# A change to a kernel

A Trainium2 kernel in raw Bass. Each change is traced through the code before it is run; then its result is given, and at the end why.

## The inputs

From the reference program:

~~~python
D_MODEL = 1024
BATCH = 1
SEQ = 256
DEPTH = 2
D_MIX = D_MODEL
ATT_HEADS = 8
ATT_HD = 64
D_ATT = ATT_HEADS * ATT_HD
D_CONV = 256
CONV_GROUPS = 4
CONV_K = 31
D_RNN = 256
RNN_BLOCKS = 4
RNN_BD = D_RNN // RNN_BLOCKS
RNN_CONV_K = 4
RG_C = 8.0
Q_BLOCK = 128
EPS = 1e-6
Q0, Q1 = 0, D_ATT
K0, K1 = Q1, Q1 + D_ATT
V0, V1 = K1, K1 + D_ATT
F0, F1 = V1, V1 + ATT_HEADS
C0, C1 = F1, F1 + 2 * D_CONV
R0, R1 = C1, C1 + D_RNN
G0, G1 = R1, R1 + D_RNN
N_IN = G1
PEER_HEADS = 8
N_KEYS = 128
N_EXPERTS = N_KEYS * N_KEYS
D_KEY = 256
D_HALF = D_KEY // 2
TOPK = 16
TOK_CHUNK = 128
GRID_W = 64
CTX_LEN = 256
N_EVEN = (DEPTH + 1) // 2
N_ODD = DEPTH // 2
MIX_WIDTH = D_MODEL
DA_HEADS = 4
DA_DK = 64
DA_DV = 2 * DA_DK
MLA_HEADS = 4
MLA_NOPE = 128
MLA_ROPE = 64
MLA_V = 128
MLA_Q_LORA = 256
MLA_KV_LORA = 128
EV_IN = 3 * DA_HEADS * 2 * DA_DK + MLA_Q_LORA + MLA_KV_LORA + MLA_ROPE
NA_HEADS = 16
NA_DH = 64
NA_KH = 8
NA_KW = 16
D_FF = -(-8 * D_MODEL // (3 * 256)) * 256
def setup_inputs(seed=0):
    out = dict(first_inputs(seed))
    for name, value in second_inputs(seed + 1).items():
        if name != "x":
            out[name + "_2"] = value
    return out
def setup_inputs(seed=0):
    import zlib
    import numpy as np
    out = dict(_drawn_inputs(seed))
    spreads = {}
    factors = {'norm1_g': 4.226,
     'conv_dw_b': 3.557,
     'conv_ln_g': 5.264,
     'conv_ln_b': 5.631,
     'rg_b_r': 8.0,
     'rg_b_i': 8.0,
     'norm2_g': 4.131,
     'final_g': 5.522,
     'norm_mix_g_2': 3.751,
     'da_q_g_2': 7.094,
     'da_k_g_2': 8.0,
     'da_lq1_2': 64.0,
     'da_lk1_2': 64.0,
     'da_lq2_2': 8.0,
     'da_lk2_2': 8.0,
     'da_out_g_2': 3.143,
     'mla_q_a_g_2': 8.0,
     'mla_kv_a_g_2': 8.0,
     'mla_q_g_2': 8.0,
     'mla_k_g_2': 8.0,
     'mla_kr_g_2': 8.0,
     'na_q_g_2': 8.0,
     'na_k_g_2': 8.0,
     'na_rpb_2': 7.107}
    for name, (base, spread) in spreads.items():
        noise = np.random.default_rng([zlib.crc32(name.encode()), seed]).standard_normal(out[name].shape)
        drawn = base * np.exp(spread * noise) if base else spread * noise
        out[name] = __import__('jax').numpy.asarray(drawn.astype(out[name].dtype))
    for name, factor in factors.items():
        out[name] = (out[name] * factor).astype(out[name].dtype)
    return out
~~~

## The kernel

This version passes the check below. Parts that the changes do not touch are left out, as marked.

~~~python
import math
from contextlib import ExitStack
import numpy as np
import concourse.bass as bass
from concourse import mybir
F32 = mybir.dt.float32
F32R = mybir.dt.float32r
BF16 = mybir.dt.bfloat16
U32 = mybir.dt.uint32
ALU = mybir.AluOpType
ACT = mybir.ActivationFunctionType
AXX = mybir.AxisListType.X
P = 128
D = 1024
C = D // P
T = 256
T2 = 2 * T
# ... lines 18 to 26 left out
LEAD = 3
# ... lines 28 to 51 left out
SB = [MOD0, MOD0 + PROJ[0] + N_OUT + N_FIN + N_FOUT]
# ... lines 53 to 61 left out
for _name, _w in ([(f"{n}{l}", w) for l in range(L) for n, w in (
# ... lines 63 to 65 left out
        [("gfin", C), ("cc", 2 * C), ("daq", 1), ("dak", 1), ("lq", 2), ("lk", 2), ("dao", 1),
         ("mqa", 2), ("mkva", 1), ("mqn", 1), ("mqr", 1), ("mk", 1), ("mkr", 1), ("naq", 1), ("nak", 1),
# ... lines 68 to 110 left out
def constants(i):
# ... lines 112 to 155 left out
    put("nak", twice(i["na_k_g_2"][0]))
# ... lines 157 to 207 left out
def build(nc, wts, mod_d, cst_d, keys_d, mla_d, bias_d, x_d, ctx_d, out_d, stop_after=None):
    ctx = ExitStack()
    with ctx:
# ... lines 211 to 213 left out
        def S(name):
            if name not in sems:
                sems[name] = ctx.enter_context(nc.semaphore(name))
            return sems[name]
        X = sb("X", [P, C, T2])
# ... lines 219 to 222 left out
        sb("HR_room", [P, 2, C, T2])
        HR = nc.alloc_sbuf_tensor_at("HR", [P, 2, C, T2], F32R, offset=at_hr)
        HA = nc.alloc_sbuf_tensor_at("HA", [P, 2 * C * T2], F32, offset=at_hr)
        Hh, Hl = HR[:, 0], HR[:, 1]
        NAR = 24976
        at_arena = nc.sbuf_base
        arena = sb("arena", [P, NAR])
        FR = nc.alloc_sbuf_tensor_at("FR", [P, 2, 2 * MVF, T2], F32R, offset=at_arena + 4 * 12288)
# ... lines 231 to 236 left out
        col = sb("col", [P, 112])
        rt8, rr8 = col[:, 32:40], col[:, 40:48]
        grt8, grr8 = ([col[:, a + 8 * i:a + 8 * i + 8] for i in range(2)] for a in (70, 92))
        csp = sb("csp", [P, C, 32])
        modv = [sb(f"modv{l}", [P, N_MOD, 2]) for l in range(L)]
        bank = [ctx.enter_context(nc.psum_tensor(f"bank{i}", [P, 512], F32)) for i in range(8)]
        XS = slice(T, T2)
        def k(name, a=0, b=None):
            at, w = CONST[name]
            return K[:, at + a:at + (w if b is None else b)]
# ... lines 247 to 273 left out
        hi0 = top[0]
# ... lines 275 to 282 left out
        assert top[0] <= hi0
# ... lines 284 to 300 left out
        oh0 = top[0]
        ohb = half(2 * 8 * 16 * 16)
        cand, cand2 = area(16, NCAND, at=oh0), area(NCAND)
        shifts, place, shiftu = area(3, 2 * P, at=oh0), area(2 * P), area(3, 2 * P)
        shiftu = shiftu.bitcast(U32)
        assert top[0] <= oh0 + 8 * 16 * 16
        top[0] = oh0
        Aoh = [half(BT * P).rearrange("p (a b c) -> p a b c", b=P, c=2) for _ in range(2)]
        iotar = half(2 * P).rearrange("p (a b) -> p a b", b=2)
        i12u, ciu = i12.bitcast(U32), ci.bitcast(U32)
        rankb = area(2 * P, at=qs0).bitcast(BF16).rearrange("p (a b) -> p a b", a=2)
        keyd = area(2 * P).bitcast(BF16).rearrange("p (a b c) -> p a b c", a=16, c=2)
        iota16 = area(16).bitcast(BF16).rearrange("p (a c) -> p a c", c=2)
        assert top[0] <= g0
        raw, vda = area(12, T2, at=0), area(4, 512)
        raw2, vml = area(12, T2), area(4, 512)
        sqg = [area(2, T2) for _ in range(2)]
        top[0] = hi0
        sq2 = area(C, T2)
        gA, gF = area(C, 2), area(C, 2)
        mix2 = sq2
        HA4 = HA[:, :].rearrange("p (a c t) -> p a c t", a=2, c=C)
        mslot = [HA4[:, i // 2, 4 * (i % 2):4 * (i % 2) + 4, 0:T] for i in range(MSLOT)]
        mstage = [X[:, 2 * i:2 * i + 2, 0:T] for i in range(2)]
        def macc(b):
            return bank[7 if b < MODS[1][0] else 2 if b < MODS[2][0] else 5]
        def mturn(b):
            return bank[4 if b < MODS[1][0] else 3 if b < MODS[2][0] else 6]
        mlaw = area(24 * P, at=hi0).rearrange("p (a b) -> p a b", b=P)
        top[0] = hi0 + C * T2 + 4 * C
        AT = [area(4, P) for _ in range(2)]
        sqd = [area(T2) for _ in range(2)]
        rtmp = [sqd[0][:, i * T:(i + 1) * T] for i in range(2)]
        grt32, grr32 = area(32), area(32)
        assert top[0] <= NAR
        Pb = sqg
        hid, sg = area(KF, T2, at=0), [area(T2) for _ in range(2)]
# ... lines 338 to 343 stand in the diff
        G_MLA, G_DA, G_NA = 11, 19, 23
        MLA_AT = (1, 3, 5, 7, 8, 9, 10, 11)
        ROPE_AT = (0, 1, 2, 3, 4, 5, 6, 7, 8, 10, 11, 12, 13)
        MIX = (((0, 1), (2, 3), (4, 5), (6,), (7,)), ((0, 1), (2, 3), (4, 5, 6), (7,)))
        MIX_AT = ((28, 29, 30, 31, 33), (41, 49, 61, 65))
        OUT_RES = 4 * C
        SPLITS = {}
        _n = 0
        for name_, pieces in (("n1.0", 4), ("m0", 4), ("n2.0", 4), ("n1.1", 4), ("m1", 4), ("n2.1", 4),
                              ("c0", 8), ("a0", 8), ("m2", 5), ("f0", 16), ("a1", 16), ("m3", 4), ("f1", 8)):
            SPLITS[name_] = (_n, _n + pieces)
            _n += pieces
        MIX_PARTS = ((6, 7), (0, 1, 2), (3,), (4, 5))
        OUT_ORDER = [c for p in MIX_PARTS for c in p]
        MULS, _n = {}, 0
        for name_ in ("n1.0", "n2.0", "n1.1", "n2.1", "c0", "a0", "f0", "a1", "f1"):
            MULS[name_] = (_n, _n + SPLITS[name_][1] - SPLITS[name_][0])
            _n = MULS[name_][1]
        def squares_of(name):
            if name[0] == "n":
                return sq1
            return {"fin": mixT, "c0": sq2[:, :, 0:T], "a0": sq2[:, :, XS], "f1": sq2[:, :, 0:T]}.get(name, sq2)
        NORMS = ["n1.0", "n2.0", "n1.1", "n2.1", "c0", "fin", "a0", "f0", "a1", "f1"]
        def spread_bank(name):
            return bank[5 if name == "fin" else 4]
        def pieces_of(name):
            if name in ("c0", "a0", "f1"):
                return [(c, 0 if name == "c0" else 1) for c in range(C)]
            if name == "a1":
                return [(c, s_) for s_ in (1, 0) for c in range(C)]
            return [(c, s_) for c in range(C) for s_ in (0, 1)]
        def blocks_of(name):
            return 4 if name in ("f0", "a1") else 2
        ident = k("ident")
        one2, half2 = k("ones", 0, 2), k("half").rearrange("p (a b) -> p a b", b=64)[:, :, 0]
        rope_tiles = [raw[:, i, :] for i in (0, 1, 2, 3, 4, 5, 6, 7, 11)] + [raw2[:, 2 * h + 1, :] for h in range(4)]
# ... lines 380 to 406 left out
        def _(pe):
            def mm(out, lhsT, rhs, first, last):
                return nc.tensor.matmul(out, lhsT, rhs, start=first, stop=last)
# ... lines 410 to 448 left out
            def value_tile(i, j, tts, first, ready=None):
                w = high(i)
                xs = [slice(first + tt * P, first + (tt + 1) * P) for tt in range(tts)]
# ... lines 452 to 491 left out
            mm(bank[6][:, 0:2], k("ones"), col[:, 60:62], True, True).then_inc(S("lam_mm"), 1)
            for l in range(L):
# ... lines 494 to 538 left out
                def head_scores(h):
                    po, hc, b = slice(64 * (h % 2), 64 * (h % 2) + 64), h // 2, bank[4 + h % 2]
                    if h >= 2:
                        pe.wait_ge(S("att_sc"), HEADS * l + h - 1)
                    mm(b[:, 0:P], qT[po, hc, 0:P], kT[po, hc, 0:P], True, True)
                    mm(b[:, P:3 * P], qT[po, hc, P:T], kT[po, hc, :], True, True).then_inc(S("att_mm"), 1)
                head_scores(0)
                for h in range(HEADS + 2):
# ... lines 547 to 550 left out
                    if h >= 2:
                        g = h - 2
                        po, hc = slice(64 * (g % 2), 64 * (g % 2) + 64), g // 2
# ... lines 554 to 557 left out
                        mm(yb[po, 0:T], vtok[:, 0, g * HD:(g + 1) * HD], PT[g % 2][:, 0:T], True, False)
                        mm(yb[po, P:T], vtok[:, 1, g * HD:(g + 1) * HD], PT[g % 2][:, T:3 * P], False, True)\
# ... lines 560 to 688 left out
            def group_sum(j, first, srcs, ones_, width):
                pe.wait_ge(S("gn_sq"), j + 1)
                if j - first >= 4:
                    pe.wait_ge(S("gn_out"), j - 3)
# ... lines 693 to 706 left out
            def rope_turn(r_):
                if r_ >= 9:
                    pe.wait_ge(S("gn_out"), G_MLA + r_ - 8)
# ... lines 710 to 724 left out
            for l in range(L):
                b1 = SB[l]
                b2 = b1 + PROJ[l]
                b3 = b2 + N_OUT
                b4 = b3 + N_FIN
                xs = slice(0, T2) if l == 0 else XS
                w_ = T2 if l == 0 else T
# ... lines 732 to 739 left out
                if l == 0:
                    for i in range(16):
                        if i < 12:
                            if i >= 4:
                                pe.wait_ge(S("pj_ev"), i - 3)
                            feature_tile(b1 + i, bank[i % 4][:, :], *Hw, ready=None if i else lambda c: SPLITS["a0"][0] + c + 1)
                        else:
                            value_tile(b1 + i, i - 12, 4, 0, lambda tt: pe.wait_ge(S("pj_ev"), 9 + tt))
                        j = i - 3
                        if 0 <= j < 11:
                            group_sum(j, 0, 2 if j == 8 else 1, k("half") if j < 8 else k("ones"), T2)
                    pe.wait_ge(S("mla_in"), 16)
                    pe.wait_ge(S("gn_out"), 11)
                    for o in range(16):
# ... lines 754 to 769 left out
                        if o - 3 in MLA_AT:
                            j = MLA_AT.index(o - 3)
                            pe.wait_ge(S("gn_out"), G_MLA + j)
# ... lines 773 to 776 left out
                    pe.wait_ge(S("gn_out"), G_DA)
                    pe.wait_ge(S("rope_out"), len(rope_tiles))
                    def scores(n):
                        hh, qt = n // 4, n % 4
                        nk = 2 * P if qt < 2 else T2
                        qsl = slice(qt * P, (qt + 1) * P)
# ... lines 783 to 785 left out
                        if hh < 4:
                            for i in range(2):
                                po = slice(64 * i, 64 * i + 64)
                                m = mm(bank[sb_ + i][:, 0:nk], raw[po, hh, qsl], raw[po, 4 + hh, 0:nk], True, True)
# ... lines 790 to 793 left out
                        m.then_inc(S("u_mm"), 1)
                    scores(0)
                    for n in range(34):
                        if n + 1 < 32:
                            scores(n + 1)
                        if n >= 2:
                            g = n - 2
                            hh, qt = g // 4, g % 4
                            if hh >= 2 and qt == 0:
                                pe.wait_ge(S("o_ev"), hh - 1)
                            vals = vda if hh < 4 else vml
                            apply_unit(g, 2 if qt < 2 else 4, bank[6 + hh % 2][:, qt * P:(qt + 1) * P],
                                       lambda i, vals=vals, h=hh % 4: vals[:, i, h * P:(h + 1) * P])
                        if 1 <= n <= 32:
                            transpose_unit(n - 1, 2 if (n - 1) % 4 < 2 else 4)
                        if 18 <= n < 22:
                            h = n - 18
                            pe.wait_ge(S("u_exp"), 15)
                            token_sum(G_DA + h, bank[1][:, 8 * h:8 * h + 8], sqd[h % 2].unsqueeze(1), 1)
                        if 24 <= n < 28:
                            h = n - 24
                            pe.wait_ge(S("u_exp"), 16)
                            if h >= 2:
                                pe.wait_ge(S("gn_out"), G_DA + h - 1)
                            token_spread(8 + h, bank[3 - 2 * (h % 2)], grr32[:, 8 * h:8 * h + 8])
                    pe.wait_ge(S("gn_out"), G_NA)
                else:
                    for i in range(24):
                        if 4 <= i < 16:
                            pe.wait_ge(S("pj_ev"), 32 + i - 3)
                        if i < 8:
                            feature_tile(b1 + i, bank[i % 4][:, 0:T], *Hx, ready=None if i else lambda c: SPLITS["a1"][0] + c + 1)
                        elif i < 16:
                            if i == 8:
                                pe.wait_ge(S("h_out"), SPLITS["a1"][1])
                            feature_tile(b1 + i, bank[i % 4][:, :], *Hw)
                        else:
                            value_tile(b1 + i, i % 4, 4, 0, lambda tt, i=i: pe.wait_ge(S("pj_ev"), 32 + i - 3 + tt))
# ... lines 832 to 838 stand in the diff
                        h, qt = (n - 32) // 2, n % 2
# ... lines 840 to 847 stand in the diff
                            scores(n + 1)
                        if n >= 34:
                            g = n - 2
                            h, qt = (g - 32) // 2, g % 2
                            hc = h // 2
                            po = slice(64 * (h % 2), 64 * (h % 2) + 64)
                            if hc >= 2 and h % 2 == 0 and qt == 0:
                                pe.wait_ge(S("o_ev"), 8 + hc - 1)
                            apply_unit(g, 4, bank[6 + hc % 2][po, qt * P:(qt + 1) * P],
                                       lambda i, h=h: vN[:, i, h * HD:(h + 1) * HD])
                        if n == 33:
                            keep_clock(6, bank[1])
                        if 33 <= n <= 64:
                            transpose_unit(n - 1, 4)
                Hf = (Hh[:, :, xs], Hl[:, :, xs])
                for m_ in range(C):
                    if m_ >= 4:
                        pe.wait_ge(S("res_ev"), 2 * C * l + m_ - 3)
                    feature_tile(b2 + m_, bank[m_ % 4][:, 0:w_], *Hf,
                                 ready=None if m_ else lambda c: SPLITS[f"m{2 + l}"][0] + 1 + [c in p for p in MIX[l]].index(True))
                    if m_ >= 2:
                        norm_sums(f"f{l}", m_ - 2, 1)
                if l:
                    keep_clock(4, bank[4])
                norm_sums(f"f{l}", C - 2, 2)
                if l:
                    keep_clock(3, bank[4])
                norm_spread(f"f{l}")
                keep_clock(8, bank[0])
                for m_ in range(KF):
                    if m_ >= 2:
                        pe.wait_ge(S("hid"), KF * l + m_ - 1)
                    for g in range(2):
                        feature_tile(b3 + 2 * m_ + g, bank[2 * (m_ % 2) + g][:, 0:w_], *Hf,
                                     ready=None if m_ or g else lambda c: SPLITS[f"f{l}"][0] + (2 - l) * (c + 1))
                for half in range(2):
                    for j in range(KF // 2):
# ... lines 885 to 904 left out
        def _(act):
# ... lines 906 to 914 left out
            def hi(upto, it=0):
                while hi_next[0] <= min(upto, (NTILES if stop_after is None else stop_after) - 1):
# ... lines 917 to 919 left out
                    nc.scalar.copy(Wh[:, i % SPL], ring[:, i % RAW]).then_inc(S("hi_done"), 1)
                    hi_next[0] += 1
            def split_high(name, srcs):
                for n, (o, x_) in enumerate(srcs):
                    if name[0] != "m":
                        act.wait_ge(S("h_mul"), MULS[name][0] + n + 1)
                    nc.scalar.copy(o, x_).then_inc(S("h_hi"), 1)
            def value_evac(group, out, tt, tts, tile, sem):
# ... lines 928 to 931 left out
                nc.scalar.copy(out, bank[tt][:, :]).then_inc(S(sem), 1)
# ... lines 933 to 935 left out
            hi(LEAD - 1)
            def mod_evac(l, b):
                act.wait_ge(S("mod_mm"), 4 * (MODB * l + b + 1))
                after(act, S("mod_tp"), MODB * l + b - 1)
                nc.scalar.copy(mstage[b % 2], macc(b)[:, :].rearrange("p (a b) -> p a b", a=2)).then_inc(S("mod_ev"), 1)
            for _i in range(2):
                nc.scalar.copy(col[:, 90 + _i:91 + _i], eps[:, :]).then_inc(S("h_ev"), 1)
            act.wait_ge(S("lam_mm"), 1)
            nc.scalar.activation(col[:, 62:64], bank[6][:, 0:2], ACT.Exp).then_inc(S("lam_exp"), 1)
            act.wait_ge(S("x_in"), 16)
            for l in range(L):
# ... lines 947 to 953 left out
                def evac(i, out, src, func=ACT.Copy, scale=1.0):
                    act.wait_ge(S("tile_done"), l * N1 + i + 1)
                    nc.scalar.activation(out, src, func, scale=scale).then_inc(S("proj_ev"), 1)
                    hi(l * N1 + i + LEAD)
                for i in range(16):
                    b = bank[i % 4][:, 0:T]
                    if i < 2:
                        evac(i, cvA[:, i, :], b)
                        if i == 1:
# ... lines 963 to 965 left out
                            nc.scalar.activation(col[:, 2:4], col[:, 0:2], ACT.Exp, scale=-1.0).then_inc(S("lamexp"), 1)
# ... lines 967 to 995 left out
                for n in range(4):
# ... lines 997 to 1001 left out
                    hi(l * N1 + 16 + n + LEAD)
# ... lines 1003 to 1005 left out
                def mix_high(p):
                    cs = MIX_PARTS[p]
                    nc.scalar.copy(Hh[:, cs[0]:cs[-1] + 1, XS], mixT[:, cs[0]:cs[-1] + 1, :]).then_inc(S("h_hi"), 1)
                for h in range(HEADS + 2):
                    if h < HEADS:
# ... lines 1011 to 1013 left out
                        nm = col[:, 8 + 2 * (h % 2):10 + 2 * (h % 2)]
                        sm = col[:, 12 + 2 * (h % 2):14 + 2 * (h % 2)]
# ... lines 1016 to 1021 left out
                    if 1 <= h <= HEADS:
# ... lines 1023 to 1026 left out
                        nc.scalar.copy(PT[g % 2][:, :], bank[6 + g % 2][:, 0:3 * P]).then_inc(S("pt_ev"), 1)
                    if h >= 2:
                        g = h - 2
                        if g % 2:
                            act.wait_ge(S("pv_mm"), HEADS * l + g + 1)
                            nc.scalar.copy(mixT[:, g // 2, :], bank[(g // 2) % 2][:, 0:T]).then_inc(S("y_ev"), 1)
# ... lines 1033 to 1052 left out
                for m_ in range(N_OUT + 1):
                    if m_ < N_OUT:
                        act.wait_ge(S("tile_done"), l * N1 + N_IN + m_ + 1)
                        hi(l * N1 + N_IN + m_ + LEAD)
# ... lines 1057 to 1062 left out
                for j in range(N_WQ):
# ... lines 1064 to 1068 left out
                    nc.scalar.copy(qs[j % 2][:, :], bank[j % 2][:, 0:T]).then_inc(S("qs_ev"), 1)
                    hi(l * N1 + N_IN + N_OUT + j + LEAD)
                p0 = l * N1 + N_IN + N_OUT + N_WQ
                for pi, (kind, q, qb) in enumerate(PHASES):
                    base = p0 + pi * EQ
                    following = PHASES[pi + 1] if pi + 1 < len(PHASES) else (None, 0, None)
                    def h_high(s, it, q, base):
                        act.wait_ge(S("tile_done"), base + s - MV + 1 + R * it)
                        act.wait_ge(S("setup"), 1)
                        nc.scalar.copy(Hh[:, s % MV, 0:T], GH[q % 2][:, bass.ds(it * R + s, 1), :]
# ... lines 1079 to 1084 left out
                    if kind == "v":
                        def body(it, q=q, base=base):
                            for s in range(R):
# ... lines 1088 to 1090 left out
                                hi_next[0] = base + s + LEAD
                                hi(base + s + LEAD, it)
                        steps(act, EQ // R, False, body, True)
                        hi_next[0] = base + EQ + LEAD
# ... lines 1095 to 1097 left out
                    def body(it, q=q, base=base):
                        for s in range(R):
# ... lines 1100 to 1108 left out
                            hi_next[0] = base + s + LEAD
                            hi(base + s + LEAD, it)
                    steps(act, EQ // R, False, body, True)
                    hi_next[0] = base + EQ + LEAD
# ... lines 1113 to 1116 left out
                for half in range(2):
                    nc.scalar.copy(acc[:, half, 0, :], bank[4 + half][:, :]).then_inc(S("acc_first"), 1)
# ... lines 1119 to 1138 left out
            def mix_high(l, p):
                cs = MIX[l][p]
                xs_ = slice(0, T2) if l == 0 else XS
                nc.scalar.copy(Hh[:, cs[0]:cs[-1] + 1, xs_], mix2[:, cs[0]:cs[-1] + 1, xs_]).then_inc(S("h_hi"), 1)
            def unit_out(n, nk):
# ... lines 1144 to 1146 left out
                nc.scalar.copy(AT[n % 2][:, 0:nk, :], bank[4 + n % 2][:, 0:nk * P].rearrange("p (a b) -> p a b", b=P))\
                    .then_inc(S("u_ptev"), 1)
            def norm_shift(l, name, sh):
                for n, (c, s_) in enumerate(pieces_of(name)):
                    act.wait_ge(S("h_mul"), MULS[name][0] + n + 1)
                    xs = slice(s_ * T, (s_ + 1) * T)
                    nc.scalar.activation(Hh[:, c, xs], sq2[:, c, xs], ACT.Identity, bias=modv[l][:, sh * C + c, s_:s_ + 1])\
                        .then_inc(S("h_hi"), 1)
            for l in range(L):
                b1 = SB[l]
                b2 = b1 + PROJ[l]
                b3 = b2 + N_OUT
                w_ = T2 if l == 0 else T
                xs = slice(0, T2) if l == 0 else XS
# ... lines 1161 to 1171 left out
                if l == 0:
                    srcs = [[raw[:, i, :]] for i in range(8)] + [[raw[:, 8, :], raw[:, 9, :]], [raw[:, 10, :]], [raw[:, 11, :]]]
                    counts = [64] * 8 + [256, 128, 64]
                    for i in range(16):
                        if i < 15:
                            act.wait_ge(S("tile_done"), b1 + i + 1)
                        if i < 12:
                            nc.scalar.copy(raw[:, i, :], bank[i % 4][:, :]).then_inc(S("pj_ev"), 1)
                        elif i == 15:
                            for tt in range(4):
                                value_evac(2, vda[:, tt, :], tt, 4, b1 + 15, "pj_ev")
                        if 1 <= i < 12:
                            act.wait_ge(S("pj_ev"), i + 1)
                            squares(i - 1, srcs[i - 1], T2)
                        if 0 <= i - 3 < 11:
                            group_root(i - 3, 0, counts[i - 3], T2)
                        hi(b1 + i + LEAD)
                    for o in range(16):
# ... lines 1190 to 1193 left out
                        if o < 12:
                            nc.scalar.copy(raw2[:, o, :], bank[o % 4][:, :]).then_inc(S("pj_ev"), 1)
                        else:
                            nc.scalar.copy(vml[:, :, (o - 12) * P:(o - 11) * P],
                                           bank[o % 4][:, :].rearrange("p (a b) -> p a b", a=4)).then_inc(S("pj_ev"), 1)
                        if o in MLA_AT:
                            j = MLA_AT.index(o)
                            act.wait_ge(S("pj_ev"), 16 + o + 1)
                            squares(G_MLA + j, [raw2[:, 2 * j, :], raw2[:, 2 * j + 1, :]] if j < 4 else [raw2[:, 4 + j, :]], T2)
                    for n in range(34):
                        if n < 32:
                            hh, qt = n // 4, n % 4
                            nk = 2 * P if qt < 2 else T2
# ... lines 1207 to 1210 left out
                            for i in range(2 if hh < 4 else 1):
                                m = nc.scalar.activation(Pb[n % 2][:, i, 0:nk], bank[2 * (n % 2) + i][:, 0:nk], ACT.Exp,
                                                         bias=col[:, a0 + i:a0 + i + 1],
                                                         accum_out=col[:, a0 + 2 + i:a0 + 3 + i])
                            m.then_inc(S("u_exp"), 1)
                        if 1 <= n <= 32:
                            unit_out(n - 1, 2 if (n - 1) % 4 < 2 else 4)
                        if n >= 2:
                            g = n - 2
                            if g % 4 == 3:
                                act.wait_ge(S("u_pv"), g + 1)
                                nc.scalar.copy(mix2[:, g // 4, :], bank[6 + (g // 4) % 2][:, :]).then_inc(S("o_ev"), 1)
                        if 17 <= n < 21:
                            h = n - 17
                            act.wait_ge(S("o_ev"), h + 1)
                            if h >= 2:
                                act.wait_ge(S("gn_ss"), G_DA + h - 1)
                            nc.scalar.activation(sqd[h % 2], mix2[:, h, :], ACT.Square).then_inc(S("gn_sq"), 1)
                        if n == 22:
                            act.wait_ge(S("gn_ss"), G_DA + 4)
                            nc.scalar.activation(grt32, bank[1][:, 0:32], ACT.Sqrt, bias=eps[:, :], scale=1.0 / P)\
                                .then_inc(S("gn_rt"), 4)
                        if n in MIX_AT[0]:
                            p = MIX_AT[0].index(n)
                            act.wait_ge(S("gn_out"), G_DA + min(4, MIX[0][p][-1] + 1))
                            act.wait_ge(S("o_ev"), MIX[0][p][-1] + 1)
                            mix_high(0, p)
                else:
                    for i in range(24):
                        if i < 16 or i % 4 < 3:
                            act.wait_ge(S("tile_done"), b1 + i + 1)
                        if i < 8:
                            nc.scalar.copy(qN[:, i, :], bank[i % 4][:, 0:T]).then_inc(S("pj_ev"), 1)
                        elif i < 16:
                            nc.scalar.copy(kN[:, i - 8, :], bank[i % 4][:, :]).then_inc(S("pj_ev"), 1)
                        elif i % 4 == 3:
                            for tt in range(4):
                                value_evac(i // 4 - 1, vN[:, tt, (i // 4 - 4) * 512:(i // 4 - 3) * 512], tt, 4, b1 + i, "pj_ev")
                        if 1 <= i < 17:
                            j = i - 1
                            act.wait_ge(S("pj_ev"), 32 + i)
                            squares(G_NA + j, [qN[:, j, :] if j < 8 else kN[:, j - 8, :]], T if j < 8 else T2)
# ... lines 1253 to 1258 stand in the diff
                            act.wait_ge(S("u_pt"), n - 1)
                            a0 = 24 + 4 * (n % 2)
                            nc.scalar.activation(Pb[n % 2][:, 0, :], Pb[n % 2][:, 1, :], ACT.Exp, bias=col[:, a0:a0 + 1],
                                                 accum_out=col[:, a0 + 2:a0 + 3]).then_inc(S("u_exp"), 1)
                        if 33 <= n <= 64:
                            unit_out(n - 1, 4)
                        if n >= 34:
                            g = n - 2
                            if g % 4 == 3:
                                hc = (g - 32) // 4
                                act.wait_ge(S("u_pv"), g + 1)
                                nc.scalar.copy(mix2[:, hc, XS], bank[6 + hc % 2][:, 0:T]).then_inc(S("o_ev"), 1)
                        if n in MIX_AT[1]:
                            p = MIX_AT[1].index(n)
                            act.wait_ge(S("o_ev"), 8 + MIX[1][p][-1] + 1)
                            mix_high(1, p)
                for m_ in range(C + 1):
                    if m_ < C:
                        act.wait_ge(S("tile_done"), b2 + m_ + 1)
                        hi(b2 + m_ + LEAD)
                    if m_ >= 1:
                        act.wait_ge(S("res_ev"), 2 * C * l + m_)
                        norm_square(f"f{l}", X[:, :, xs], m_ - 1, 1)
                norm_root(f"f{l}")
                norm_shift(l, f"f{l}", 3)
                def hid_high(n):
                    j, b = n % (KF // 2), 2 * (n % MVF)
                    nc.scalar.copy(Fh[:, b:b + 2, 0:w_], hid[:, 2 * j:2 * j + 2, 0:w_]).then_inc(S("mv_hi"), 1)
                for m_ in range(KF):
                    act.wait_ge(S("tile_done"), b3 + 2 * m_ + 1)
                    if m_ >= 2:
                        act.wait_ge(S("hid"), KF * l + m_ - 1)
                    nc.scalar.activation(sg[m_ % 2][:, 0:w_], bank[2 * (m_ % 2)][:, 0:w_], ACT.Silu).then_inc(S("silu"), 1)
                    hi(b3 + 2 * m_ + LEAD)
                    act.wait_ge(S("tile_done"), b3 + 2 * m_ + 2)
                    hi(b3 + 2 * m_ + 1 + LEAD)
# ... lines 1295 to 1297 left out
                hi(b4 + LEAD)
                for n in range(KF):
# ... lines 1300 to 1304 left out
                    hi(b4 + n + 1 + LEAD)
# ... lines 1306 to 1310 left out
        def _(dve):
# ... lines 1312 to 1325 left out
            def lo(upto, it=0):
                while lo_next[0] <= min(upto, (NTILES if stop_after is None else stop_after) - 1):
                    i = lo_next[0]
                    if any(a <= i < b for a, b in POOL_TILES):
                        lo_next[0] += 1
                        continue
                    if any(i == b for _, b in POOL_TILES):
                        dve.wait_ge(S("lo_done"), i)
                    dve.wait_ge(S("hi_done"), i + 1 + R * it)
                    v.tensor_tensor(Wl[:, i % SPL], ring[:, i % RAW], Wh[:, i % SPL], ALU.subtract).then_inc(S("lo_done"), 1)
                    lo_next[0] += 1
            def split_low(name, srcs):
                for n, (o, x_, h_) in enumerate(srcs):
                    dve.wait_ge(S("h_hi"), SPLITS[name][0] + n + 1)
                    v.tensor_tensor(o, x_, h_, ALU.subtract).then_inc(S("h_out"), 1)
# ... lines 1341 to 1346 left out
            def norm_split(name, x, gains):
                norm_inverse(name)
                for p in range(5):
# ... lines 1350 to 1354 left out
                    if p >= 1:
                        c = 2 * (p - 1)
                        dve.wait_ge(S("h_hi"), SPLITS[name][0] + p)
                        v.tensor_tensor(Hl[:, c:c + 2, XS], sq1[:, c:c + 2, :], Hh[:, c:c + 2, XS], ALU.subtract)\
# ... lines 1359 to 1373 left out
            seq(v.tensor_tensor(col[:, 60:62], k("lq"), k("lk"), ALU.mult))
            dve.nop().then_inc(S("lam_prod"), 1)
            for a, name, scale in ((64, "daq", 0.125), (65, "mqn", 192 ** -0.5), (66, "mqr", 192 ** -0.5),
                                   (67, "naq", 0.125), (68, "dao", 1.0 - LAM_INIT)):
                seq(v.tensor_scalar(col[:, a:a + 1], k(name), scale, None, ALU.mult))
            lo(LEAD - 1)
            dve.wait_ge(S("lam_exp"), 1)
            seq(v.tensor_tensor(nlam[:, :], col[:, 62:63], col[:, 63:64], ALU.subtract))
            seq(v.tensor_scalar(nlam[:, :], nlam[:, :], LAM_INIT, None, ALU.add))
            for l in range(L):
# ... lines 1384 to 1387 left out
                v.scalar_tensor_tensor(out=col[:, 0:2], in0=lam, scalar=-1.0, in1=lam, op0=ALU.mult, op1=ALU.max).then_inc(S("lam_abs"), 1)
# ... lines 1389 to 1392 left out
                lo(t0 + 1 + LEAD)
# ... lines 1394 to 1396 left out
                lo(t0 + 2 + LEAD)
# ... lines 1398 to 1404 left out
                lo(t0 + 3 + LEAD)
                dve.wait_ge(S("lamexp"), l + 1)
                log1p(col[:, 2:4], col[:, 4:6], col[:, 6:8], col[:, 16:18])
                seq(v.tensor_scalar(col[:, 18:20], lam, -1.0, 0.0, ALU.mult, ALU.max))
                seq(v.scalar_tensor_tensor(out=col[:, 18:20], in0=col[:, 16:18], scalar=2.0, in1=col[:, 18:20],
                                           op0=ALU.mult, op1=ALU.add))
                seq(v.tensor_scalar(col[:, 20:22], col[:, 18:20], -8.0, None, ALU.mult))
                dve.wait_ge(S("proj_ev"), N_EV * l + 4)
                seq(v.tensor_tensor(ypad[:, :, TAPS - 1:], cvA[:, :, :], cvG[:, :, :], ALU.mult))
                lo(t0 + 5 + LEAD)
# ... lines 1415 to 1441 left out
                for i in range(6):
                    lo(lo_next[0])
                    taps(2 + 2 * i, 4 + 2 * i)
                dve.wait_ge(S("rg_ev"), 2 * l + 2)
                for c in range(2):
                    m = v.tensor_scalar(la[:, c, :], rg[:, c, :], col[:, 20 + c:21 + c], None, ALU.mult)
                m.then_inc(S("loga"), 1)
                lo(lo_next[0])
# ... lines 1450 to 1453 left out
                lo(lo_next[0])
# ... lines 1455 to 1458 left out
                lo(lo_next[0])
                taps(16, 18)
                gate_bias(0)
                lo(lo_next[0])
# ... lines 1463 to 1465 left out
                lo(lo_next[0])
# ... lines 1467 to 1470 left out
                lo(t0 + N_IN - 2 + LEAD)
                gate_bias(2)
                lo(t0 + N_IN - 1 + LEAD)
# ... lines 1474 to 1476 left out
                def mix_low(p):
                    cs = MIX_PARTS[p]
                    dve.wait_ge(S("h_hi"), SPLITS[f"m{l}"][0] + p + 1)
                    v.tensor_tensor(Hl[:, cs[0]:cs[-1] + 1, XS], mixT[:, cs[0]:cs[-1] + 1, :], Hh[:, cs[0]:cs[-1] + 1, XS],
                                    ALU.subtract).then_inc(S("h_out"), 1)
                for h in range(HEADS + 1):
                    if h < HEADS:
# ... lines 1484 to 1492 left out
                        nm = col[:, 8 + 2 * (h % 2):10 + 2 * (h % 2)]
                        v.tensor_reduce(nm[:, 0:1], s_[:, 0:P], AXX, ALU.max, negate=True)
                        v.tensor_reduce(nm[:, 1:2], s_[:, P:], AXX, ALU.max, negate=True).then_inc(S("att_mx"), 1)
                    if h >= 1:
                        g = h - 1
                        dve.wait_ge(S("att_exp"), HEADS * l + g + 1)
                        sm = col[:, 12 + 2 * (g % 2):14 + 2 * (g % 2)]
# ... lines 1500 to 1525 left out
                for m_ in range(N_OUT):
                    lo(t0 + N_IN + m_ + LEAD)
# ... lines 1528 to 1536 left out
                for j in range(N_WQ):
                    if j == 2:
                        mod_add(l, *MODS[2])
                    lo(t0 + N_IN + N_OUT + j + LEAD)
# ... lines 1541 to 1548 left out
                def beside():
                    lo(lo_next[0])
# ... lines 1551 to 1564 left out
                v.tensor_tensor(svf, svf, ssf.unsqueeze(2).broadcast_to([P, 16, 16]), ALU.subtract).then_inc(S("sv_sub"), 1)
# ... lines 1566 to 1615 left out
                lo(p0 + EQ + GATELESS - 1)
                for tt in range(2):
                    dve.wait_ge(S("gt_mm"), 2 * l + tt + 1)
                    ts, b = slice(tt * P, (tt + 1) * P), bank[2 + tt]
                    v.tensor_copy(if12h[:, :, ts], b[:, P:3 * P].rearrange("p (a b) -> p a b", a=2))
                    seq(v.tensor_copy(gpart[:, 0, ts], b[:, 0:P]))
                    seq(v.tensor_tensor(grest[:, ts], b[:, 0:P], gpart[:, 0, ts], ALU.subtract))
                    seq(v.tensor_copy(gpart[:, 1, ts], grest[:, ts]))
                    seq(v.tensor_tensor(grest[:, ts], grest[:, ts], gpart[:, 1, ts], ALU.subtract))
# ... lines 1625 to 1652 left out
                def h_low(it, s, q):
                    dve.wait_ge(S("mv_hi"), NKEY * l + q * EQ + s + 1 + R * it)
                    v.tensor_tensor(Hl[:, s % MV, 0:T], GH[q % 2][:, bass.ds(it * R + s, 1), :]
                                    .rearrange("p o t -> p (o t)"), Hh[:, s % MV, 0:T], ALU.subtract)\
# ... lines 1657 to 1659 left out
                for pi, (kind, q, qb) in enumerate(PHASES):
# ... lines 1661 to 1670 left out
                    if pi == 1:
                        lo(base + GATELESS - 1 + LEAD)
                        for i, what in enumerate(GATED_U1):
# ... lines 1674 to 1680 left out
                            else:
                                lo(base + GATELESS + GATED_U1[:i].count("t") + LEAD)
                        continue
                    def body(it, kind=kind, q=q, qb=qb, base=base):
                        for s in range(R):
# ... lines 1686 to 1695 left out
                            lo_next[0] = base + s + LEAD
                            lo(base + s + LEAD, it)
                    steps(dve, EQ // R, False, body, True)
                    lo_next[0] = base + EQ + LEAD
# ... lines 1700 to 1712 left out
            def norm_scaled(l, name, gains, sh):
                norm_inverse(name)
                pieces = pieces_of(name)
                for n in range(len(pieces) + 2):
                    if n < len(pieces):
                        c, s_ = pieces[n]
                        xs = slice(s_ * T, (s_ + 1) * T)
# ... lines 1720 to 1722 left out
                    if n >= 2:
                        c, s_ = pieces[n - 2]
                        xs = slice(s_ * T, (s_ + 1) * T)
                        dve.wait_ge(S("h_hi"), SPLITS[name][0] + n - 1)
                        v.scalar_tensor_tensor(out=Hl[:, c, xs], in0=sq2[:, c, xs], scalar=modv[l][:, sh * C + c, s_:s_ + 1],
                                               in1=Hh[:, c, xs], op0=ALU.add, op1=ALU.subtract).then_inc(S("h_out"), 1)
# ... lines 1729 to 1734 left out
            def group_scale(j, first, tiles_, width):
                b = bank[4 + (j - first) % 4][:, 0:width]
                dve.wait_ge(S("gn_rt"), j + 1)
                seq(v.reciprocal(b, b))
                for t_, gain in tiles_:
                    m = v.scalar_tensor_tensor(out=t_, in0=t_, scalar=gain, in1=b, op0=ALU.mult, op1=ALU.mult)
                m.then_inc(S("gn_out"), 1)
            def token_scale(t, tiles_, b):
# ... lines 1743 to 1745 left out
                m.then_inc(S("gn_out"), 1)
# ... lines 1747 to 1754 left out
            def mix_low(l, p):
                cs = MIX[l][p]
                xs_ = slice(0, T2) if l == 0 else XS
                dve.wait_ge(S("h_hi"), SPLITS[f"m{2 + l}"][0] + p + 1)
                v.tensor_tensor(Hl[:, cs[0]:cs[-1] + 1, xs_], mix2[:, cs[0]:cs[-1] + 1, xs_], Hh[:, cs[0]:cs[-1] + 1, xs_],
                                ALU.subtract).then_inc(S("h_out"), 1)
            def residual(l, m_, b, gate, count):
                for s_ in ((0, 1) if l == 0 else (1,)):
                    xs = slice(s_ * T, (s_ + 1) * T)
# ... lines 1764 to 1767 left out
            for l in range(L):
                b1 = SB[l]
                b2 = b1 + PROJ[l]
                b3 = b2 + N_OUT
                b4 = b3 + N_FIN
                w_ = T2 if l == 0 else T
# ... lines 1774 to 1776 left out
                if l == 0:
                    gains = [col[:, 64:65]] * 4 + [k("dak")] * 4
                    groups = [[(raw[:, j, :], gains[j])] for j in range(8)] + \
                        [[(raw[:, 8 + c, :], k("mqa", c, c + 1)) for c in range(2)], [(raw[:, 10, :], k("mkva"))], [(raw[:, 11, :], k("mkr"))]]
                    for j in range(11):
                        lo(b1 + min(j + 3, 15) + LEAD)
                        group_scale(j, 0, groups[j], T2)
                    lo(b1 + 15 + LEAD)
                    groups = [[(raw2[:, 2 * j, :], col[:, 65:66]), (raw2[:, 2 * j + 1, :], col[:, 66:67])] for j in range(4)] + \
# ... lines 1786 to 1794 left out
                            j = MLA_AT.index(o - 3)
                            token_scale(j, groups[j], bank[6])
                        if o in ROPE_AT:
                            rope(ROPE_AT.index(o))
                    for n in range(33):
                        if n < 32:
                            hh, qt = n // 4, n % 4
                            nk = 2 * P if qt < 2 else T2
                            dve.wait_ge(S("u_mm"), n + 1)
                            a0 = 24 + 4 * (n % 2)
                            for i in range(2 if hh < 4 else 1):
                                m = v.tensor_reduce(col[:, a0 + i:a0 + i + 1], bank[2 * (n % 2) + i][:, 0:nk], AXX, ALU.max,
                                                    negate=True)
                            m.then_inc(S("u_mx"), 1)
                        if n >= 1:
                            g = n - 1
                            nk = 2 * P if g % 4 < 2 else T2
                            a0 = 26 + 4 * (g % 2)
                            p = Pb[g % 2]
                            dve.wait_ge(S("u_exp"), g + 1)
                            if g < 16:
                                seq(v.reciprocal(col[:, a0:a0 + 2], col[:, a0:a0 + 2]))
                                seq(v.tensor_scalar(col[:, a0 + 1:a0 + 2], col[:, a0 + 1:a0 + 2], nlam[:, :], None, ALU.mult))
                                seq(v.tensor_scalar(p[:, 1, 0:nk], p[:, 1, 0:nk], col[:, a0 + 1:a0 + 2], None, ALU.mult))
                                v.scalar_tensor_tensor(out=p[:, 0, 0:nk], in0=p[:, 0, 0:nk], scalar=col[:, a0:a0 + 1],
                                                       in1=p[:, 1, 0:nk], op0=ALU.mult, op1=ALU.subtract).then_inc(S("u_p"), 1)
                            else:
                                seq(v.reciprocal(col[:, a0:a0 + 1], col[:, a0:a0 + 1]))
                                v.tensor_scalar(p[:, 0, 0:nk], p[:, 0, 0:nk], col[:, a0:a0 + 1], None, ALU.mult)\
                                    .then_inc(S("u_p"), 1)
                        if n == 23:
                            dve.wait_ge(S("gn_rt"), G_DA + 4)
                            v.reciprocal(grr32, grt32).then_inc(S("tn_ri"), 4)
                        if 25 <= n < 29:
                            h = n - 25
                            token_scale(8 + h, [(mix2[:, h, :], col[:, 68:69])], bank[3 - 2 * (h % 2)])
                        if n - 1 in MIX_AT[0]:
# ... lines 1832 to 1841 stand in the diff
                            h, qt = (n - 32) // 2, n % 2
                            a0 = 24 + 4 * (n % 2)
                            dve.wait_ge(S("u_mm"), n + 1)
                            dve.wait_ge(S(f"bias{h % NB}"), 16 * (h // NB + 1))
                            dve.wait_ge(S("u_exp"), n - 1)
                            p, b = Pb[n % 2], bank[2 * (n % 2)]
                            v.tensor_copy(p[:, 1, 0:T], b[:, 0:T])
                            v.tensor_tensor(p[:, 1, T:], b[:, T:], nab[h % NB][:, qt, :], ALU.add).then_inc(S("u_sc"), 1)
                            dve.wait_ge(S("u_sc"), n - 31)
                            v.tensor_reduce(col[:, a0:a0 + 1], p[:, 1, :], AXX, ALU.max, negate=True).then_inc(S("u_mx"), 1)
                        if n >= 33:
                            g = n - 1
                            a0 = 26 + 4 * (g % 2)
                            dve.wait_ge(S("u_exp"), g + 1)
                            seq(v.reciprocal(col[:, a0:a0 + 1], col[:, a0:a0 + 1]))
                            v.tensor_scalar(Pb[g % 2][:, 0, :], Pb[g % 2][:, 0, :], col[:, a0:a0 + 1], None, ALU.mult)\
                                .then_inc(S("u_p"), 1)
                        if n - 1 in MIX_AT[1]:
                            mix_low(1, MIX_AT[1].index(n - 1))
                    mix_low(1, len(MIX[1]) - 1)
                for m_ in range(C):
                    lo(b2 + m_ + LEAD)
                    dve.wait_ge(S("tile_done"), b2 + m_ + 1)
                    residual(l, m_, m_ % 4, 2, m_)
                dve.wait_ge(S("res_ev"), 2 * C * l + C)
                norm_scaled(l, f"f{l}", gF, 3)
                def hid_low(n):
                    j, b = n % (KF // 2), 2 * (n % MVF)
                    dve.wait_ge(S("mv_hi"), L * NKEY + KF * l + n + 1)
                    v.tensor_tensor(Fl[:, b:b + 2, 0:w_], hid[:, 2 * j:2 * j + 2, 0:w_], Fh[:, b:b + 2, 0:w_], ALU.subtract)\
                        .then_inc(S("mv_lo"), 1)
                for m_ in range(KF):
                    lo(b3 + 2 * m_ + 1 + LEAD)
                    dve.wait_ge(S("tile_done"), b3 + 2 * m_ + 2)
                    dve.wait_ge(S("silu"), KF * l + m_ + 1)
                    v.tensor_tensor(hid[:, m_, 0:w_], sg[m_ % 2][:, 0:w_], bank[2 * (m_ % 2) + 1][:, 0:w_], ALU.mult)\
                        .then_inc(S("hid"), 1)
                    if KF - 4 <= m_ < KF - 4 + MVF:
                        hid_low(m_ - KF + 4)
                for n in range(KF):
                    lo(b4 + n + LEAD)
# ... lines 1883 to 1893 left out
        def _(pool):
            def rests(n):
                a, b = POOL_TILES[n]
                pool.wait_ge(S("lo_done"), a)
                def body(it, count=R):
                    for s in range(count):
                        i = a + s
                        pool.wait_ge(S("hi_done"), i + 1 + R * it)
                        nc.gpsimd.tensor_tensor(Wl[:, i % SPL], ring[:, i % RAW], Wh[:, i % SPL], ALU.subtract)\
# ... lines 1903 to 1939 left out
~~~

## The check

Each version is built for the chip and then run in the instruction-level simulator with its race detector on. The run must end, and the outputs must be finite and agree with the reference within bounds. A version can fail by a data race, a semaphore race, a deadlock, NaN or inf, wrong values, a read of memory that it has not written, or a refusal by the build. The simulator fills memory that was never written with NaN and refuses most reads of bytes that still belong to an earlier tile.

## Change 1, to the kernel above

~~~diff
--- before.py
+++ after.py
@@ -338,6 +338,10 @@
         Fh, Fl = FR[:, 0], FR[:, 1]
         assert 12288 >= KF * T2 + 2 * T2 and 12288 + 4 * MVF * T2 <= hi0
         qN, kN, vN = area(C, T, at=0), area(C, T2), area(4, D)
+        qNl = nc.alloc_sbuf_tensor_at("qNl", [P, C, T], F32R, offset=at_arena)
+        kNl = nc.alloc_sbuf_tensor_at("kNl", [P, C, T2], F32R, offset=at_arena + 4 * C * T)
+        kNh = nc.alloc_sbuf_tensor_at("kNh", [P, C, T2], F32R, offset=at_arena + 4 * 12288)
+        qNh = nc.alloc_sbuf_tensor_at("qNh", [P, C, T2], F32R, offset=at_arena + 4 * hi0)[:, :, 0:T]
         NB = 4
         nab = [area(2, T) for _ in range(NB)]
         assert top[0] <= hi0 - 2048
@@ -832,7 +836,6 @@
                         j = i - 3
                         if 0 <= j < 16:
                             group_sum(G_NA + j, G_NA, 1, k("half"), T if j < 8 else T2)
-                    pe.wait_ge(S("gn_out"), G_NA + 16)
                     pe.wait_ge(S("pj_ev"), 32 + 24)
                     keep_clock(4, bank[1])
                     def scores(n):
@@ -840,8 +843,12 @@
                         po = slice(64 * (h % 2), 64 * (h % 2) + 64)
                         if n >= 34:
                             pe.wait_ge(S("u_sc"), n - 32 - 1)
-                        mm(bank[2 * (n % 2)][:, :], qN[po, h // 2, qt * P:(qt + 1) * P], kN[po, h // 2, :], True, True)\
-                            .then_inc(S("u_mm"), 1)
+                        qs_, j = slice(qt * P, (qt + 1) * P), h // 2
+                        if n % 4 == 0:
+                            pe.wait_ge(S("na_lo"), j + 1)
+                        mm(bank[2 * (n % 2)][:, :], qNh[po, j, qs_], kNh[po, j, :], True, False)
+                        mm(bank[2 * (n % 2)][:, :], qNl[po, j, qs_], kNh[po, j, :], False, False)
+                        mm(bank[2 * (n % 2)][:, :], qNh[po, j, qs_], kNl[po, j, :], False, True).then_inc(S("u_mm"), 1)
                     scores(32)
                     for n in range(32, 66):
                         if n + 1 < 64:
@@ -1253,6 +1260,11 @@
                         if 0 <= i - 3 < 16:
                             group_root(G_NA + i - 3, G_NA, 64, T if i - 3 < 8 else T2)
                         hi(b1 + i + LEAD)
+                        if 14 <= i < 14 + C:
+                            j = i - 14
+                            act.wait_ge(S("gn_out"), G_NA + 8 + j + 1)
+                            nc.scalar.copy(qNh[:, j, :], qN[:, j, :])
+                            nc.scalar.copy(kNh[:, j, :], kN[:, j, :]).then_inc(S("na_hi"), 1)
                     for n in range(32, 66):
                         if n < 64:
                             act.wait_ge(S("u_mx"), n + 1)
@@ -1832,10 +1844,18 @@
                             mix_low(0, MIX_AT[0].index(n - 1))
                     mix_low(0, len(MIX[0]) - 1)
                 else:
-                    for j in range(16):
-                        lo(b1 + j + 3 + LEAD)
-                        group_scale(G_NA + j, G_NA, [(qN[:, j, :], col[:, 67:68]) if j < 8 else (kN[:, j - 8, :], k("nak"))],
-                                    T if j < 8 else T2)
+                    for j in range(16 + 3):
+                        if j < 16:
+                            lo(b1 + j + 3 + LEAD)
+                            group_scale(G_NA + j, G_NA, [(qN[:, j, :], col[:, 67:68]) if j < 8 else (kN[:, j - 8, :], k("nak"))],
+                                        T if j < 8 else T2)
+                        else:
+                            lo(b1 + 2 * j - 11 + LEAD)
+                        if j >= 11:
+                            h = j - 11
+                            dve.wait_ge(S("na_hi"), h + 1)
+                            v.tensor_tensor(qNl[:, h, :], qN[:, h, :], qNh[:, h, :], ALU.subtract)
+                            v.tensor_tensor(kNl[:, h, :], kN[:, h, :], kNh[:, h, :], ALU.subtract).then_inc(S("na_lo"), 1)
                     lo(b1 + 23 + LEAD)
                     for n in range(32, 65):
                         if n < 64:
~~~

### Trace

1. Hunks in order.
 - Allocations: new F32R names qNl (arena float 0, C·T), kNl (float C·T), kNh (float 12288) and qNh (float `hi0`, first T columns of a T2 row).
 - PE: the wait `gn_out >= G_NA + 16` goes.
 - PE scores: one fp32 matmul becomes three F32R matmuls into bank 0 or 2, gated by `na_lo`.
 - ACT: at i = 14..21, after `hi`, a wait on `gn_out`, copies to qNh and kNh, and an increment of `na_hi`.
 - DVE: the loop over 16 becomes 19 trips, with new `lo` targets for j ≥ 16 and subtractions that increment `na_lo`.

2. Where do the new buffers lie? C·T = 2048 and C·T2 = 4096 floats. qN is 0..2048, kN 2048..6144, vN 6144..10240, and four `nab` of 512 end at 12288. So qNl and kNl cover exactly qN and kN. kNh is 12288..16384. `raw`, `vda`, `raw2`, `vml` add to 6144+2048+6144+2048 = 16384, so `sqg` (which is Pb) starts at 16384, just past kNh. No overlap with Pb or `nab`.

3. kNh shares bytes with `raw2`, `vml` and FR. `vml` is read in layer 0's attention. FR is written in layer 0's feed-forward and read by PE there. Layer 1's ACT copy follows waits on `tile_done` of layer 1 tiles, and PE matmuls complete in order, so those readers are finished. Layer 1's `hid_high` comes after `tile_done` from b3, behind every score on PE. Ordered on both sides.

4. qNh lies in sq2 = mix2, columns 0:T. Layer 1 writes `mix2[:, hc, XS]`, the other half. The a1 norm uses both halves of sq2, but PE waits `h_out >= SPLITS["a1"][1]` at i == 8, and ACT at i = 14 has waited for `tile_done` b1+15. The f1 squares in 0:T come after `tile_done` b2+1, past all scores. This alias holds.

5. Operand legality. DVE subtracts SBUF from SBUF, in place for qNl and kNl with identical element addresses. ACT copies SBUF to SBUF. The three matmuls have F32R on both sides, 64 rows of contraction, 512 output columns in one bank, and flags first / middle / last. The Trainium skill has only the first matmul of a group clear the written bits, which fits. Nothing refused on the printed lines.

6. Removed wait. It also kept PE away from banks 4..7 while `group_scale` used them. After it, PE writes bank 1 (`keep_clock`) and banks 0 and 2 (scores). Their evacuations are covered by `pj_ev >= 56`. The transposes into 4/5 need `Pb`, made ready by `u_p`, which DVE issues after its whole `group_scale` loop. Bank 6/7 products follow the transposes. Data for chunk j is covered by `na_lo >= j + 1` at n = 32 + 4j; n = 33..35 reuse chunk 0, n = 60 uses chunk 7 and needs 8. DVE makes h = 0..7, eight increments. Enough.

7. ACT side: i = 14 waits `gn_out >= G_NA + 9`, so the scales j = 0..8 are done: qN chunk 0 and kN chunk 0 are final. i = 21 waits G_NA + 16. The `na_hi` count is 8. The increment sits on the second copy; the skill calls ScalarE's queue strict FIFO, so the first copy precedes it there.

8. Does the ACT/DVE handshake turn for j ≤ 15? With LEAD = 3, DVE at j calls `lo(b1 + j + 6)`; ACT at i has called `hi(b1 + i + 3)`.
 - j = 8: needs hi tile b1+14, given at i = 11. `gn_rt` for group 8 is also made at i = 11.
 - j = 11: needs b1+17, given at i = 14; then `na_hi` 1, also at i = 14, whose `gn_out` G_NA+9 is already there.
 - j = 15: needs b1+21, given at i = 18; then `na_hi` 5, at i = 18, needing `gn_out` from j = 12.
 PE tile 14+k needs lo tile b1+14+k, done by DVE at j = 8+k. No cycle.

9. The trips j ≥ 16, with `lo(b1 + 2 * j - 11 + LEAD)`:
 - j = 16: 32−11+3 = 24. ACT gives b1+24 at i = 21, which needs PE tile 21, whose low part came at j = 15. `na_hi` 6 came at i = 19. Passes.
 - j = 17: 34−11+3 = 26. ACT gives b1+26 at i = 23, its last trip, which needs PE tiles up to 23; lows to b1+24 exist. Passes.
 - j = 18: 36−11+3 = 28. DVE must take tiles b1+27 and b1+28, each behind `dve.wait_ge(S("hi_done"), i + 1 + R * it)` with it = 0.
 The old code's last call here was `lo(b1+23+LEAD)`, b1+26, which matches ACT's last `hi`. That agreement is exceeded by two tiles.

10. Can ACT reach b1+27 some other way? After i = 23 it enters `for n in range(32, 66)`, whose first line is `act.wait_ge(S("u_mx"), n + 1)`, i.e. 33. `u_mx` 33 is incremented by DVE at n = 32, after the loop that holds j = 18. The next printed `hi` is `hi(b2 + m_ + LEAD)`; b2 = b1 + 24 by the 24 projection tiles, so b1+27 comes at m_ = 0, after `tile_done` b2+1. PE issues that only after all scores, and scores(60) needs `na_lo` 8, which DVE raises after the `lo` of j = 18.

11. Do the limits in `lo` save it? `min(upto, NTILES - 1)` does not cut, since the output and feed-forward tiles follow b1+24. A skip applies only to POOL_TILES, whose definition is left out; the printed Pool body steps with R per iteration like the expert phases of the first block, and DVE itself calls `lo(b2 + m_ + LEAD)` for these tiles. Nothing printed excuses 27 and 28.

12. Weighing. Placement, counts, banks and the removed wait all hold. The cycle is certain on every schedule: DVE at j = 18 waits for `hi_done` of tile b1+27, ACT waits for `u_mx` 33, and DVE is the one to raise it. PE can go no further than the scores that `u_sc` and `na_lo` allow. The forecast is a deadlock in layer 1's neighbourhood attention, before any wrong value can reach an output.

Verdict before the run: it deadlocks (chance of passing: 4 in 100).

### Result

The version deadlocked.

~~~text
DeadlockException: Deadlock detected!
simulate(): machine quiescent with 27 timeline(s) still parked — deadlock:
  core 0 I-15457: parked on SemWait { wait: SyncWait { sync_type: semaphore, id: 190, ant_name: Some("u_sc"), wait_mode: sem_ge_imm, wait_value: Some(1), wait_reg: None }, receive_overhead_ns: 29 }
  core 0 I-23263: parked on SemWait { wait: SyncWait { sync_type: semaphore, id: 214, ant_name: Some("u_mx"), wait_mode: sem_ge_imm, wait_value: Some(33), wait_reg: None }, receive_overhead_ns: 4 }
  core 0 I-32250: parked on SemWait { wait: SyncWait { sync_type: semaphore, id: 122, ant_name: Some("hi_done"), wait_mode: sem_ge_imm, wait_value: Some(718), wait_reg: None }, receive_overhead_ns: 7 }
[cut]
~~~

## Trying a fix

Steps 9 and 10 found it. ACT parks on `u_mx` 33, DVE likely on `hi_done` 718 (tile b1+27), PE on `u_sc` 1; the message is cut there. `2 * j - 11` overshoots at j = 18; the target must stay within ACT's b1+26, and `j + 3` ends at b1+24.

~~~diff
--- before.py
+++ after.py
@@ -1851,5 +1851,5 @@
                                         T if j < 8 else T2)
                         else:
-                            lo(b1 + 2 * j - 11 + LEAD)
+                            lo(b1 + j + 3 + LEAD)
                         if j >= 11:
                             h = j - 11
~~~

Trips 16, 17 and 18 now take tiles up to b1+22, b1+23 and b1+24, which ACT supplies at i = 19, 20 and 21, the same trips that raise `na_hi` 6, 7 and 8. The later `lo(b1 + 23 + LEAD)` takes the rest. No new wait appears. The remaining risk is what the deadlock hid: the aliased buffers and the split products have not yet run to the end, though their ordering traces clean. Chance of passing: 86 in 100.

The patched version passed the check.

The pass confirms that the new targets break the cycle, and that the three-product scores, aliased buffers and removed `gn_out` wait hold in the simulator; the patched version was not run on a chip. It cures the fault with no added wait and keeps the whole change. It gives up only the further lead of trips 16 to 18: b1+25 and b1+26 now follow the last `na_lo`. By the trace, a cap at b1+26 on the old target would also serve; it was not run.

## Why change 1 failed

The rule comes from the code: each tile that `lo` takes waits for its `hi_done`, so DVE may ask, before it raises what ACT waits for next, only for tiles that ACT releases before it stops at that wait. Before the change, `lo(b1 + 23 + LEAD)` was DVE's last call before the scores and matched ACT's last `hi`. A chip would hang too, since the waits are the program's own semaphores.

The trace in hindsight. Steps 9 and 10 decided it, and both hold. The message supports step 11, which rested partly on the left-out POOL_TILES: a `hi_done` wait is parked, as it would be if DVE did not skip the tile; that its value means tile b1+27 rests on a `b1` that is not printed. Step 12's limit on PE is sharpened to the `u_sc` wait of `scores(34)`, well before the `na_lo` 8 that `scores(60)` would need. The pass of the patched version shows that the placement, banks and removed wait of steps 2 to 7 hold in the simulator.

To carry over. When a loop that drains a staged weight queue gains trips or a new stride, compute the last index it requests and compare it with the last index the producing engine releases before that engine waits on something this loop's engine issues later.
